# A change to a kernel

A Trainium2 kernel in Tile. Each change is traced through the code before it is run; then its result is given, and at the end why.

## The inputs

From the reference program:

~~~python
D_MODEL = 1024
BATCH = 1
SEQ = 512
DEPTH = 2
GRID_W = 64
CTX_LEN = 256
A_GROUPS = 4
A_GROUP_DIM = 128
A_WIDTH = A_GROUPS * A_GROUP_DIM
B_WIDTH = 512
CONV_WIDTH = 31
CONV_PAD = (CONV_WIDTH - 1) // 2
AB_IN = A_WIDTH + 2 * B_WIDTH
AB_MIX = A_WIDTH + B_WIDTH
C_HEADS = 4
C_KV_HEADS = 2
C_GROUP = C_HEADS // C_KV_HEADS
C_HEAD_DIM = 128
C_WIDTH = C_HEADS * C_HEAD_DIM
C_KV_WIDTH = C_KV_HEADS * C_HEAD_DIM
D_HEADS = 4
D_NOPE = 128
D_ROPE = 64
D_V = 128
Q_LORA = 384
KV_LORA = 256
D_WIDTH = D_HEADS * D_V
CD_IN = C_WIDTH + 2 * C_KV_WIDTH + Q_LORA + KV_LORA + D_ROPE
CD_SPLITS = [C_WIDTH, C_WIDTH + C_KV_WIDTH, C_WIDTH + 2 * C_KV_WIDTH,
             C_WIDTH + 2 * C_KV_WIDTH + Q_LORA, C_WIDTH + 2 * C_KV_WIDTH + Q_LORA + KV_LORA]
CD_MIX = C_WIDTH + D_WIDTH
Q_BLOCK = 128
ROPE_THETA = 10000.0
N_GROUPS = 4
EXPERTS_PER_GROUP = 8
N_EXPERTS = N_GROUPS * EXPERTS_PER_GROUP
TOP_K = 2
EXPERT_FF = 512
EXPERT_BLOCK = 128
N_MOD = 6
RMS_EPS = 1e-6
DEPTH_2 = 1
def setup_inputs(seed=0):
    out = dict(first_inputs(seed))
    for name, value in second_inputs(seed + 1).items():
        if name != "x":
            out[name + "_2"] = value
    return out
def setup_inputs(seed=0):
    import zlib
    import numpy as np
    out = dict(_drawn_inputs(seed))
    spreads = {}
    factors = {'ctx': 4.233,
     'norm_mix_g': 3.633,
     'conv_b': 6.257,
     'conv_norm_g': 4.451,
     'q_norm_g': 8.0,
     'k_norm_g': 8.0,
     'cq_norm_g': 8.0,
     'ckv_norm_g': 8.0,
     'w_uq': 2.687,
     'router_grp_b': 5.963,
     'router_exp_b': 7.002,
     'norm_ffn1_2': 2.935,
     'norm_mix_2': 4.056,
     'cmp_pe_k_2': 8.0,
     'cmp_pe_v_2': 3.309,
     's5_a_re_2': 64.0,
     's5_a_im_2': 17.019,
     's5_log_dt_2': 20.285,
     's5_b_re_2': 29.726,
     's5_b_im_2': 32.011,
     's5_c_re_2': 31.025,
     's5_c_im_2': 31.909,
     's5_b_glu_2': 64.0,
     'norm_ffn2_2': 3.22,
     'norm_ple_2': 52.584}
    for name, (base, spread) in spreads.items():
        noise = np.random.default_rng([zlib.crc32(name.encode()), seed]).standard_normal(out[name].shape)
        drawn = base * np.exp(spread * noise) if base else spread * noise
        out[name] = jnp.asarray(drawn.astype(out[name].dtype))
    for name, factor in factors.items():
        out[name] = (out[name] * factor).astype(out[name].dtype)
    return out
~~~

## The kernel

This version passes the check below. Parts that the changes do not touch are left out, as marked.

~~~python
from contextlib import ExitStack
from itertools import chain
import numpy as np
import concourse.bass as bass
import concourse.tile as tile
import concourse.bacc as bacc
from concourse import mybir
from concourse.bass_utils import run_bass_kernel_spmd
DT = mybir.dt
F32 = DT.float32
F32R = DT.float32r
BF = DT.bfloat16
# ... lines 13 to 17 left out
L, CL, T, D = 512, 256, 768, 1024
KD = 8
CH = 1024
EPS = 1e-6
AX = mybir.AxisListType
NE = 32
NX = 15
FIRST = (2, 2)
MANY = (8, 4)
Q_LORA, KV_LORA = 384, 256
BIG = 1 << 20
SEGS = [(0, 512), (512, 256)]
class Split:
    def __init__(self, hi, lo):
        self.hi, self.lo = hi, lo
    def __getitem__(self, ix):
        return Split(self.hi[ix], self.lo[ix])
class Tiles:
    def __init__(self, n, first):
        self.n, self.parts = n, [first]
# ... lines 38 to 42 left out
class Kernel:
    def __init__(self, tc, A):
        self.tc, self.nc, self.A = tc, tc.nc, A
        self.n = 0
        self.live = []
        self.fenced, self.behind, self.last_raw, self.in_turn = 0, [], None, False
        self.pe_turn, self.pe_last = False, None
    def uid(self, s):
        self.n += 1
        return f"{s}_{self.n}"
    def spread(self, g):
        if g is not None and next(g, self) is not self:
            self.live.append(g)
    def tick(self):
        self.live = [g for g in self.live if next(g, self) is not self]
# ... lines 58 to 71 left out
    def split_tile(self, pool, shape, tag, bufs=None):
        kw = {} if bufs is None else {"bufs": bufs}
        return Split(pool.tile(shape, F32R, name=self.uid(tag + "h"), tag=tag + "h", **kw),
                     pool.tile(shape, F32R, name=self.uid(tag + "l"), tag=tag + "l", **kw))
    def turn_of(self, rings):
        at = rings[0][2][0] % sum(r[1] for r in rings)
        rings[0][2][0] += 1
        for pool, n, _, *tag in rings:
            if at < n:
                return (pool, *tag)
            at -= n
    def raw(self, src, queue=None):
        pool, *tag = self.turn_of(self.rings)
        t = pool.tile([128, CH], F32, name=self.uid("raw"), tag=(tag or ["raw"])[0])
# ... lines 86 to 91 left out
        with ExitStack() as st:
            ins = self.behind.pop(0) if self.behind else None
# ... lines 94 to 110 left out
    def fence(self):
        self.fenced = 3
    def blocks(self, src):
        total = src.shape[1]
        for o in range(0, total, CH):
            n = min(CH, total - o)
            w = self.weight(src[:, o:o + n])
            for b in range(0, n, 128):
                yield w[:, b:b + 128]
# ... lines 120 to 125 left out
        mm(ps, a.hi, b.hi, start=start, stop=False)
        mm(ps, a.hi, b.lo, start=False, stop=False)
        mm(ps, a.lo, b.hi, start=False, stop=stop)
# ... lines 129 to 132 left out
        return self.psum.tile([128, 512], F32, name=self.uid("ps"), tag=tag, bufs=self.banks[tag])
    def linear(self, blocks, X, kt, nt, segs, evac, lead=0, prek=None, each=None):
        nt = list(nt)
        while nt:
            ns, nt = (nt[:lead], nt[lead:]) if lead else (nt[:1], nt[1:])
            pss = [[self.bank() for _ in segs] for _ in ns]
# ... lines 139 to 146 left out
            lead = 0
# ... lines 148 to 163 left out
        ps = self.bank(tag)
# ... lines 165 to 179 left out
    def rows(self, r, q, tag="mm"):
        nc, n = self.nc, q.shape[-1]
        for o in range(0, n, 4):
# ... lines 183 to 185 left out
            nc.scalar.activation(r[:, 128 * o:128 * (o + c)], ps[:, :128 * c], AF.Copy)
    def normed(self, dst, k, x, r, segs, gains, shifts, pool):
        nc = self.nc
        t = pool.tile([128, x.shape[-1]], F32, name=self.uid("nt"), tag="tmp", bufs=2)
        for i, (o, c) in enumerate(segs):
            s = slice(o, o + c)
            nc.vector.scalar_tensor_tensor(t[:, s], x[:, s], gains[i], r[:, s], op0=ALU.mult, op1=ALU.mult)
            hi, lo = dst.hi[:, k, s], dst.lo[:, k, s]
            if shifts is None:
                nc.scalar.activation(hi, t[:, s], AF.Copy)
                nc.vector.tensor_tensor(lo, t[:, s], hi.bitcast(F32), ALU.subtract)
            else:
                nc.scalar.activation(hi, t[:, s], AF.Identity, bias=shifts[i])
                nc.vector.scalar_tensor_tensor(lo, t[:, s], shifts[i], hi.bitcast(F32),
                                               op0=ALU.add, op1=ALU.subtract)
    def gained(self, dst, k, x, gain):
        self.nc.scalar.activation(dst.hi[:, k], x, AF.Copy, scale=gain)
        self.nc.vector.scalar_tensor_tensor(dst.lo[:, k], x, gain, dst.hi[:, k].bitcast(F32), op0=ALU.mult, op1=ALU.subtract)
    def setup(self, ctx):
        tc, nc, A = self.tc, self.nc, self.A
# ... lines 206 to 209 left out
        self.wrings = [(pool("wsp", 3), 3, [0])]
# ... lines 211 to 220 left out
        self.gcol = cst.tile([128, 10, 8], F32, name="gcol")
        nc.gpsimd.dma_start(self.gcol, A["gcol"])
# ... lines 223 to 230 left out
        for l, n in enumerate(FIRST):
# ... lines 232 to 237 left out
    def right(self, name):
        st = ExitStack()
        return st, st.enter_context(self.tc.tile_pool(name=self.uid(name), bufs=1, side="right", reuse_waits="tile"))
    def open_x(self, ctx, n):
        st, self.xp = self.right("xp")
# ... lines 243 to 249 stand in the diff
    def load_x(self):
        self.X = self.xp.tile([128, KD, T], F32, name="X", tag="X")
        for k in range(KD):
            self.nc.sync.dma_start(self.X[:, k], self.A["xT"][:, k])
    def mod_start(self, pool):
        nc, A = self.nc, self.A
# ... lines 256 to 268 left out
    def mod_parts(self, l, a, b, step=1):
# ... lines 270 to 272 left out
        ps = self.bank("mod")
        for i, n in enumerate(ns):
# ... lines 275 to 281 left out
            yield
        t = self.mp.tile([128, 512], F32, name=self.uid("modt"), tag="fold")
        nc.scalar.activation(t, ps, AF.Copy)
        p2 = self.bank()
        for b in range(4):
            nc.tensor.matmul(p2[:, 2 * m * b:2 * m * b + 2 * m], t[:, 128 * b:128 * b + 128], self.sel[:, :2 * m],
                             start=True, stop=True)
        v = lambda u: u[:, l].rearrange("p (n b) j -> p b n j", b=4)[:, :, a:a + step * (m - 1) + 1:step]
        nc.vector.tensor_tensor(v(self.mod), p2[:, :8 * m].rearrange("p (b n j) -> p b n j", b=4, j=2),
# ... lines 291 to 295 left out
    def gain(self, pool, l, part, g, ks=slice(0, 8)):
        n = ks.stop - ks.start
        t = pool.tile([128, n, 2], F32, name=self.uid("gain"))
        self.nc.vector.scalar_tensor_tensor(t, self.mod[:, l, part * 8 + ks.start:part * 8 + ks.stop], 1.0,
                                            self.gcol[:, g, ks].unsqueeze(2).to_broadcast([128, n, 2]),
                                            op0=ALU.add, op1=ALU.mult)
        return t
    def conv(self, pool, groups, taps, out, U, cw, cb, ready):
        nc, V = self.nc, self.nc.vector
        n = 0
        w = U.shape[2] - 30
        for g in groups:
            while ready[0] <= g:
                yield
# ... lines 310 to 334 left out
    def mixer0(self):
        tc, nc, A = self.tc, self.nc, self.A
        V = nc.vector
        with ExitStack() as st:
# ... lines 339 to 398 left out
            W = self.blocks(A["w_in_ab"])
# ... lines 400 to 440 left out
            W = self.blocks(A["w_out_ab"])
            W = chain([next(W) for _ in range(16)], W)
# ... lines 443 to 469 left out
        V = self.nc.vector
        tt = v.shape[1]
        m = pool.tile([128, tt], F32, name=name + "m")
        V.tensor_reduce(m, v, axis=AX.X, op=ALU.max)
# ... lines 474 to 478 left out
        V.tensor_reduce(i, t, axis=AX.X, op=ALU.min)
# ... lines 480 to 483 left out
        nc, V = self.nc, self.nc.vector
# ... lines 485 to 489 left out
        ps = self.bank()
# ... lines 491 to 496 left out
    def router(self, l, lt, pool, p2, n_tok):
        nc = self.nc
        V = nc.vector
        tt = n_tok // 128
# ... lines 501 to 512 left out
        m1, i1, o1 = self.first_max(pool, es, 8, "a")
        V.scalar_tensor_tensor(es, o1, -1e30, es, op0=ALU.mult, op1=ALU.add)
        m2, i2, o2 = self.first_max(pool, es, 8, "b")
        ex = mk("ex", tt)
# ... lines 517 to 529 left out
        ps = self.bank()
# ... lines 531 to 536 left out
        V.tensor_reduce(rg, eg, axis=AX.X, op=ALU.add)
        V.reciprocal(rg, rg)
        den = mk("den", tt)
        V.tensor_scalar(den, ex, 1.0, None, op0=ALU.add)
# ... lines 541 to 551 left out
        V.tensor_reduce(pos, ox, axis=AX.X, op=ALU.add)
# ... lines 553 to 555 left out
    def places(self, l, pool, tt):
        V = self.nc.vector
        oh, pos, _, cnt = self.choice
# ... lines 559 to 565 left out
        V.tensor_reduce(rank, gt, axis=AX.X, op=ALU.add)
        oxr, rk = mk("ox", tt, 2, NE), mk("rk", tt, 2)
        V.tensor_tensor(oxr, oh, rank.unsqueeze(1).unsqueeze(1).to_broadcast([128, tt, 2, NE]), ALU.mult)
        V.tensor_reduce(rk, oxr, axis=AX.X, op=ALU.add)
        g, gi, odd, slot = mk("g", tt, 2), mk("gi", 2, tt, 2, dt=I32), mk("odd", 2, tt, 2), mk("slot", tt, 2)
        V.tensor_scalar(g, rk, float(n1), 0.0, op0=ALU.subtract, op1=ALU.max)
# ... lines 572 to 583 left out
        V.scalar_tensor_tensor(g, g, 128.0, pos, op0=ALU.add, op1=ALU.is_le)
        V.scalar_tensor_tensor(slot, odd[:, 0], 64.0, pos, op0=ALU.mult, op1=ALU.add)
        V.scalar_tensor_tensor(slot, g, float(BIG), slot, op0=ALU.mult, op1=ALU.add)
# ... lines 587 to 589 left out
        V = self.nc.vector
# ... lines 591 to 595 left out
        V.tensor_reduce(f, gt, axis=AX.X, op=ALU.add)
# ... lines 597 to 602 left out
        V.scalar_tensor_tensor(self.cap, self.cap, 128.0, light, op0=ALU.add, op1=ALU.add)
# ... lines 604 to 612 left out
        V = nc.vector
        tt = n_tok // 128
        n, m = rhs.shape[-1] // 3, rhs.shape[-1]
        ps = self.bank()
# ... lines 617 to 633 left out
        nc, V = self.nc, self.nc.vector
# ... lines 635 to 645 left out
        V.tensor_tensor_scan(pos, one, ok, 0.0, op0=ALU.mult, op1=ALU.add)
# ... lines 647 to 655 left out
        at = f("xat", 1)
        V.memset(at, 0.0)
        self.more = (lst, xl, at)
    def overflow(self, l, n_tok, h2d, Yd, p2, x):
        tc, nc = self.tc, self.nc
        V = nc.vector
        tt = n_tok // 128
        lst, xl, at = self.more
        oh, pos, v3, _ = self.choice
        nb = nc.values_load(xl[:, 0:1], min_val=0, max_val=NX)
# ... lines 666 to 706 left out
    eys = 2
    ahead = (24, 24)
    def moe(self, l, n_tok, fg, side_work):
        tc, nc, A = self.tc, self.nc, self.A
        V = nc.vector
        X = self.X
        tt = n_tok // 128
        segs = [s for s in SEGS if s[0] < n_tok]
        h2d = self.dram.tile([n_tok, D], F32, name=f"h2d{l}")
        Yd = self.dram.tile([2 * n_tok, D], F32, name=f"yd{l}")
        with ExitStack() as st:
# ... lines 718 to 721 left out
            with ExitStack() as st1:
                self.rings.append((st1.enter_context(tc.tile_pool(name=f"raw{l}", bufs=self.more_raw[l], reuse_waits="tile")), self.more_raw[l], None))
                wsp, n = self.wrings[0][:2]
                self.rings += [(wsp, n, None, "wh"), (wsp, n, None, "wl")]
                with ExitStack() as st2:
                    p2 = st2.enter_context(tc.tile_pool(name=f"moeh{l}", bufs=1, reuse_waits="tile"))
# ... lines 728 to 776 left out
                    def token_major():
                        for t in range(tt):
                            i = 0 if t < 4 else 1
                            for b in range(2):
                                hr = p2.tile([128, 512], F32, name=self.uid("hr"), tag="hr", bufs=self.hrs)
# ... lines 782 to 786 left out
                                if self.xshift is not None:
                                    nc.scalar.activation(hr, ps, AF.Copy, scale=q[:, t:t + 1])
                                elif 2 * t + b < self.quick:
                                    V.scalar_tensor_tensor(hr, ps, q[:, t:t + 1], sh, op0=ALU.mult, op1=ALU.add)
                                else:
                                    nc.scalar.activation(hr, ps, AF.Copy, scale=q[:, t:t + 1])
                                    nc.gpsimd.tensor_tensor(hr, hr, sh, ALU.add)
                                put_back.append(nc.sync.dma_start(h2d[128 * t:128 * t + 128, 512 * b:512 * b + 512], hr).ins)
                    self.router(l, lt, pool, p2, n_tok)
                    oh, pos, v3, _ = self.choice
                    n1 = FIRST[l] + MANY[l]
                    nb = 1 + MANY[l] + (NE - n1) // 2
                    def lists(name, one_hot, place, bufs):
                        n = one_hot.shape[-1]
                        rhs = p2.tile([128, tt, 2, 3 * n + n % 2], F32R, name=name + "rhs")
# ... lines 802 to 806 left out
                        return self.slots(pool, p2, place, rhs, n_tok, name, bufs)
                    one, place, none = [p2.tile([128, tt, 2], F32, name=x) for x in ("fone", "fplace", "fnone")]
# ... lines 809 to 814 left out
                    self.behind = [None] * self.ahead[l] + put_back[1::2]
                    with tc.issue_after(self.tok_last):
                        placed = self.places(l, p2, tt)
                    later = lists("s", *placed, 4)
                    self.order_list(l, pool, p2)
                    srow, stok, swt = [lambda b, x=x, y=y: y[:, b - 1:b] if b else x for x, y in zip(first, later)]
                turn = [0]
                for i in range(nb - 1 - MANY[l]):
# ... lines 823 to 826 left out
                with ExitStack() as st2:
                    p2 = st2.enter_context(tc.tile_pool(name=f"moee{l}", bufs=1, reuse_waits="tile"))
                    xg = [xg0] + [p2.tile([128, D], F32, name=f"xg{i}") for i in (1, 2)]
                    ex = []
                    self.in_turn = True
                    def start(e):
                        x = xg[e % 3]
                        nc.gpsimd.indirect_dma_start(
                            out=x, out_offset=None, in_=h2d,
                            in_offset=bass.IndirectOffsetOnAxis(ap=stok(turn[e]), axis=0),
                            bounds_check=n_tok - 1, oob_is_err=False)
                        ex.append(self.expert(p2, l, [self.ranked_expert(l, r) for r in ranks(turn[e])], x))
                        next(ex[e])
                    def put(e, y):
                        ysc.append(nc.gpsimd.indirect_dma_start(
                            out=Yd, out_offset=bass.IndirectOffsetOnAxis(ap=srow(turn[e]), axis=0),
                            in_=y, in_offset=None, bounds_check=2 * n_tok - 1, oob_is_err=False))
                        for s in ysc[:-1]:
                            tc.declare_no_dep(ysc[-1].ins, s.ins, reason="distinct rows")
                    toks = self.acc[:, :n_tok]
# ... lines 847 to 853 stand in the diff
                            V.scalar_tensor_tensor(YS.lo[:, o], pss[b], w, YS.hi[:, o].bitcast(F32), op0=ALU.mult, op1=ALU.subtract)
                        tokf = p2.tile([128, 1], F32, name=self.uid("tokf"), tag="tokf", bufs=2)
# ... lines 856 to 867 stand in the diff
                    def add_rows():
                        Yv = Yd.rearrange("(t p j) d -> t p j d", p=128, j=2)
                        ys = []
                        for t in range(tt):
                            ys.append(p2.tile([128, 2, D], F32, name=self.uid("yr"), tag="yr", bufs=2))
                            nc.gpsimd.dma_start(ys[t], Yv[t])
                        yield
                        for t, y in enumerate(ys):
                            V.tensor_tensor(y[:, 0], y[:, 0], y[:, 1], ALU.add)
                            for b in range(2):
# ... lines 878 to 881 left out
                                for k in range(4):
                                    xs = X[:, 4 * b + k, 128 * t:128 * t + 128]
                                    V.scalar_tensor_tensor(xs, ps[:, 128 * k:128 * k + 128], self.mcol(l, 5, 4 * b + k, 0 if t < 4 else 1),
# ... lines 885 to 891 stand in the diff
                    nc.gpsimd.memset(xg[2], 0.0)
                    for e in range(nb):
                        if e == 0:
                            with tc.issue_after(last.ins), tc.issue_after(after_q):
                                next(ex[e])
                        else:
                            if e == own[1]:
                                self.hook, self.pe_turn = (1, rows), True
                            next(ex[e])
                        if e + 1 < nb:
                            start(e + 1)
# ... lines 903 to 910 stand in the diff
                                if e == own[0]:
                                    next(rows)
                        next(ex[e])
                        if e == 2:
                            with tc.issue_after(self.split_last):
                                self.extra(pool)
                            z = p2.tile([128, 2, D], F32, name="zero", tag="yr", bufs=2)[:, 0]
                            nc.gpsimd.memset(z, 0.0)
                            for i in own:
                                put(i, z)
                        if e == self.pause:
                            self.overflow(l, n_tok, h2d, Yd, p2, xg[(e + 2) % 3])
                            self.pe_last = None
# ... lines 924 to 936 stand in the diff
                        self.pe_turn = False
                        return adds
                    sums = [self.bank() for _ in segs]
                    x2 = []
                    for k in adds:
                        if k % 2 == 0:
                            x2 += list(p2.tile([128, 2, D], F32, name=self.uid("x2"), tag="yr", bufs=2).rearrange("p a b -> a p b"))
# ... lines 944 to 956 stand in the diff
        if self.hook:
            for _ in range(self.hook[0]):
                next(self.hook[1], None)
    def pe(self, f, *a, **kw):
        with ExitStack() as st:
            if self.pe_turn and self.pe_last:
                st.enter_context(self.tc.issue_after(self.pe_last))
            i = f(*a, **kw).ins
        self.pe_last = i
        return i
    def group_sums(self, banks, lhs, xs, segs, j):
        for ps, (o, c) in zip(banks, segs):
            for g, x in enumerate(xs):
                self.pe(self.nc.tensor.matmul, ps[32 * g:32 * g + 32, :c], lhs(4 * j + g), x[:, o:o + c], start=j == 0, stop=j == 1,
                        tile_position=(0, 32 * g))
    def group_cols(self, pool, banks, segs, m, ps, tag, bufs):
        nc = self.nc
        sel = pool.tile([128, m], F32, name="qsel")
        for i in range(m):
# ... lines 976 to 985 stand in the diff
        return w.rearrange("(p k) f -> p k f", p=128)
    def expert(self, pool, l, es, x, queue=None):
        nc = self.nc
        mm = lambda *a, **kw: self.pe(nc.tensor.matmul, *a, **kw)
        XT = pool.tile([128, KD, 128], F32, name=self.uid("xt"), tag="xt", bufs=2)
        xv = x.rearrange("p (d k) -> p k d", k=KD)
        for b in range(2):
# ... lines 993 to 996 left out
            if self.xshift is not None:
                self.split_last = nc.vector.tensor_tensor(d, v, self.xshift[:, 4 * b:4 * b + 4].unsqueeze(2).to_broadcast([128, 4, 128]),
                                                          ALU.add).ins
            elif b:
                self.split_last = nc.vector.tensor_copy(d, v).ins
            else:
                nc.scalar.activation(d, v, AF.Copy)
        yield
        parts = [(slice(0, 128), {})] if len(es) == 1 else [(slice(c, c + 64), {"tile_position": (0, c)}) for c in (0, 64)]
        h = pool.tile([128, 512], F32, name=self.uid("eh"), tag="eh", bufs=2)
        for name in ("exp_w_gate", "exp_w_up"):
            ps = self.bank()
            wv = [self.ew(name, l, e) for e in es]
            for c in range(4):
                ws = [self.raw(v[:, 2 * c:2 * c + 2], queue) for v in wv]
                for k in range(2):
                    for (s, kw), w in zip(parts, ws):
                        mm(ps[s], XT[:, 2 * c + k, s], w[:, 512 * k:512 * k + 512],
                           start=c == 0 and k == 0, stop=c == 3 and k == 1, **kw)
                self.hooked()
# ... lines 1017 to 1020 left out
            yield
        HT = pool.tile([128, 4, 128], F32, name=self.uid("ht"), tag="ht", bufs=2)
        ps = self.bank("tp")
# ... lines 1024 to 1027 left out
        pss = [self.bank("dn") for _ in range(2)]
        wv = [self.ew("exp_w_down", l, e) for e in es]
        for k in range(4):
            ws = [self.raw(v[:, k], queue) for v in wv]
# ... lines 1032 to 1037 stand in the diff
        for b in range(2):
            self.nc.scalar.activation(y[:, 512 * b:512 * b + 512], pss[b], AF.Copy, scale=wt)
        return y
    def rope_into(self, pool, x, cos, sin, half, tag="sw"):
        nc = self.nc
        sw = pool.tile([128, L], F32, name=self.uid("sw"), tag=tag, bufs=2)
        for b in range(0, 128, half):
            nc.scalar.activation(sw[b:b + half], x[b ^ half:(b ^ half) + half], AF.Copy)
# ... lines 1046 to 1048 left out
    def part_norm(self, pool, xs, gains, width):
# ... lines 1050 to 1052 left out
        for i, x in enumerate(xs):
# ... lines 1054 to 1066 left out
    def attention(self, ctx, sums):
        tc, nc, A = self.tc, self.nc, self.A
        V = nc.vector
        X = self.X
# ... lines 1071 to 1073 left out
        with ExitStack() as st:
            pa = st.enter_context(tc.tile_pool(name="at", bufs=1, reuse_waits="tile"))
            new_k = lambda tag="kc", bufs=2, p=pa: self.split_tile(p, [128, T], tag, bufs)
            new_v = lambda tag="vc", bufs=2, p=pa: self.split_tile(p, [128, 6, 128], tag, bufs)
            K2, V2 = [new_k() for _ in range(2)], [new_v() for _ in range(2)]
            CQ = self.split_tile(pa, [128, 3, L], "cq")
            CKV = self.split_tile(pa, [128, 2, T], "ckv")
            KR = self.split_tile(pa, [128, T], "kr")
            hg = pa.tile([128, 7], F32, name="hg")
            nc.gpsimd.dma_start(hg, A["hgain"])
            with ExitStack() as s2:
# ... lines 1085 to 1087 left out
                self.rows(r, self.rsq(sums[:, 0], D))
                ga = self.gain(ph, 1, 1, 1)
                H = self.split_tile(ph, [128, KD, T], "H")
# ... lines 1091 to 1093 left out
                W = self.blocks(A["w_in_cd"])
# ... lines 1095 to 1197 left out
            with ExitStack() as s2:
# ... lines 1199 to 1205 left out
                self.X = X = self.xp.tile([128, 12, L], F32, name="X", tag="X")
# ... lines 1207 to 1211 left out
                self.linear(self.blocks(A["w_out_cd"]), MS, KD, range(8), [(0, L)], res, lead=2,
                            prek=lambda k: self.split(MS[:, k], M[:, k]))
    def attend(self, pool, dst, scale, qk, V):
        nc = self.nc
        for hf in range(2):
            PT = self.split_tile(pool, [128, 6, 256], "pt", 3)
            for t in range(2):
# ... lines 1219 to 1221 left out
                for i in range(2):
                    ops = qk(qs, slice(384 * i, 384 * i + 384))
                    for j, (a, b) in enumerate(ops):
# ... lines 1225 to 1231 left out
                nc.scalar.activation(P, P, AF.Copy, scale=mx[:, 3:4])
# ... lines 1233 to 1243 left out
    def norm_rows(self, dst):
        q = self.rsq(self.acc_sums(L), D)
        self.rows(dst, q)
        return q
    def right_h(self, ctx):
        st, pool = self.right("hp")
        ctx.callback(st.close)
        return self.split_tile(pool, [128, KD, L], "H")
    late = 4
    def final_rows(self, dst, dst2, sums):
        V = self.nc.vector
        s = self.small.tile([128, 2, 4], F32, name="fs")
        V.tensor_copy(s, sums[:, :8].rearrange("p (t m) -> p m t", m=2))
        r1 = self.rsq(s[:, 0], D)
        t = self.small.tile([128, 4], F32, name="fr")
        V.tensor_tensor(t, s[:, 1], r1, ALU.mult)
        V.tensor_tensor(t, t, r1, ALU.mult)
        r2 = self.rsq(t, D)
        V.tensor_tensor(r2, r2, r1, ALU.mult)
        self.rows(dst2, r2)
        self.rows(dst, r1)
    def ffn(self, g, w13, w2, adds=None):
        tc, nc, A, X = self.tc, self.nc, self.A, self.X
        V = nc.vector
        with ExitStack() as st:
            self.psums(st, **(dict(mm=8) if adds is None else dict(mm=5, tp=2, sm=1)))
            pool = st.enter_context(tc.tile_pool(name=self.uid("ffn"), bufs=1, reuse_waits="tile"))
            H = self.right_h(st)
            G = Tiles(16, self.split_tile(pool, [128, 16, L], "G"))
            r = self.acc[:, :L]
            gn = self.gcol[:, g]
            sl = ExitStack()
            if adds is not None:
# ... lines 1277 to 1283 stand in the diff
                nc.gpsimd.tensor_tensor(gs[:, :, 1], self.gcol[:, 4], self.gcol[:, 4], ALU.mult)
                sums = self.bank("sm")
                squares = []
            pend = {}
            def made(k):
                next(adds)
                self.gained(H, k, X[:, k, :L], gn[:, k:k + 1])
                x2 = lead.tile([128, L], F32, name=self.uid("x2"), tag="x2", bufs=4)
                nc.scalar.activation(x2, X[:, k, :L], AF.Square)
# ... lines 1293 to 1303 stand in the diff
                self.gained(H, k, X[:, k, :L], gn[:, k:k + 1])
                if k == self.late:
                    self.norm_rows(r)
            def each(n):
                if n == 0 and adds is not None:
# ... lines 1309 to 1318 stand in the diff
                    V.tensor_tensor(s, ps, r, ALU.mult)
                    nc.scalar.activation(s, s, AF.Silu)
                    pend[0] = s
                else:
                    s = pend[0]
# ... lines 1324 to 1333 stand in the diff
                    self.drain()
            else:
                self.linear(W, H, KD, range(2, 32), [(0, L)], evac)
            G.more(self.split_tile(st.enter_context(tc.tile_pool(name=self.uid("ffn"), bufs=1, reuse_waits="tile")), [128, 6, L], "G2"))
            self.linear(W, H, KD, range(32, 44), [(0, L)], evac)
# ... lines 1339 to 1341 left out
            self.linear(self.blocks(A[w2]), G, 22, range(8), [(0, L)], res)
    def cmul(self, orr, oi, ar, ai, br, bi, t, eng=None):
        tt = (eng or self.nc.vector).tensor_tensor
# ... lines 1345 to 1351 left out
        nc, V = self.nc, self.nc.vector
# ... lines 1353 to 1356 left out
        V.tensor_scalar(k, y, 1.4426950408889634, 12582912.0, op0=ALU.mult, op1=ALU.add)
# ... lines 1358 to 1365 left out
        V.tensor_scalar(k, k, 127.0, None, op0=ALU.add)
        V.tensor_copy(ki, k)
        V.tensor_scalar(ki, ki, 23, None, op0=ALU.logical_shift_left)
# ... lines 1369 to 1373 left out
        nc, V = self.nc, self.nc.vector
# ... lines 1375 to 1394 left out
    def s5_params(self):
        nc, A, p = self.nc, self.A, self.s5p
        V = nc.vector
# ... lines 1398 to 1400 left out
        are, aim = par[:, 0], par[:, 1]
# ... lines 1402 to 1405 left out
        ex = self.exp_exact(p, x2, "ex")
# ... lines 1407 to 1415 left out
        V.tensor_tensor(pw[:, 0, 1], ex[:, 0], co[:, 0], ALU.mult)
        V.tensor_tensor(pw[:, 1, 1], ex[:, 0], si[:, 0], ALU.mult)
# ... lines 1418 to 1425 left out
        yield
# ... lines 1427 to 1443 left out
        yield
# ... lines 1445 to 1451 left out
        for m in range(1, 6):
            yield
# ... lines 1454 to 1462 left out
    def s5_tables(self, pool):
        nc = self.nc
        V, P = nc.vector, nc.gpsimd
# ... lines 1466 to 1476 left out
        P.memset(Bd, 0.0)
        for h in range(2):
# ... lines 1479 to 1484 stand in the diff
            f = lambda i: pw[:, i, :, t4].rearrange("p k t -> p t k").unsqueeze(3).to_broadcast([128, 4, 9, 16])
            g = lambda i: bc[:, 2 + i, t4].unsqueeze(2).to_broadcast([128, 4, 9, 16])
            self.cmul(VV[:, 0], VV[:, 1], g(0), g(1), f(0), f(1), tv, P)
# ... lines 1488 to 1493 stand in the diff
            ps = self.bank()
            for i in range(2):
# ... lines 1496 to 1499 left out
            nc.scalar.activation(KA[:, 112:], ps[:, :128], AF.Copy)
            nc.sync.dma_start(kd[q], KA)
            yield
            for hf in range(2):
                ts = slice(4 * q + 2 * hf, 4 * q + 2 * hf + 2)
                WT = mk("WT", 2, 2, 8, 16)
# ... lines 1506 to 1511 stand in the diff
                    for t in range(2):
                        c = 256 * i + 128 * t
                        nc.tensor.transpose(ps[:, c:c + 128], WT[:, i, t].rearrange("p j i -> p (j i)"), self.ident)
                WO = mk("WO", 512)
                nc.scalar.activation(WO, ps, AF.Copy)
                nc.sync.dma_start(wd[q, :, hf], WO)
    def s5(self, pool, U, YT):
        tc, nc = self.tc, self.nc
        V, P, D = nc.vector, nc.gpsimd, nc.sync
# ... lines 1521 to 1534 left out
        yield
        for q in range(4):
# ... lines 1537 to 1548 left out
            nc.scalar.activation(R.rearrange("p i t c -> p (i t c)"), ps, AF.Copy)
            yield
# ... lines 1551 to 1557 left out
            yield
# ... lines 1559 to 1564 left out
            for h in range(2):
                r = slice(64 * h, 64 * h + 64)
                nc.scalar.activation(S[r, :, :, h, 1:].rearrange("p i t c -> p (i t) c"),
                                     sn[r].rearrange("p i t c -> p (i t) c"), AF.Copy)
            yield
# ... lines 1570 to 1585 left out
        nc, V, P = self.nc, self.nc.vector, self.nc.gpsimd
# ... lines 1587 to 1602 left out
        self.nc.scalar.activation(dst.hi, src, AF.Copy, scale=f)
        self.nc.vector.scalar_tensor_tensor(dst.lo, src, f, dst.hi.bitcast(F32), op0=ALU.mult, op1=ALU.subtract)
    def s5_out(self, pool, YT, MS):
        nc, V = self.nc, self.nc.vector
        YS = self.split_tile(pool, [128, 4, L], "ys")
# ... lines 1608 to 1617 left out
        nc, A = self.nc, self.A
        V = nc.vector
# ... lines 1620 to 1636 left out
        nc, A = self.nc, self.A
        V = nc.vector
        ps = self.bank("cp")
# ... lines 1640 to 1648 left out
        ps = self.bank("cp")
# ... lines 1650 to 1653 left out
        ps = self.bank("cp")
# ... lines 1655 to 1667 left out
    def mixer2(self):
        tc, nc, A = self.tc, self.nc, self.A
        V = nc.vector
        X = self.X
        ud = self.dram.tile([512, 512], F32, name="ud")
        with ExitStack() as st:
            with ExitStack() as s1:
# ... lines 1675 to 1686 left out
                with ExitStack() as s2:
# ... lines 1688 to 1722 left out
                    W = self.blocks(A["w_in_2"])
# ... lines 1724 to 1732 left out
                    pss = [self.bank() for _ in range(4)]
# ... lines 1734 to 1770 left out
        V = self.nc.vector
# ... lines 1772 to 1813 left out
        V, mm = nc.vector, nc.tensor.matmul
# ... lines 1815 to 1881 left out
        tc, nc, A = self.tc, self.nc, self.A
        V = nc.vector
        X = self.X
# ... lines 1885 to 1917 left out
    def run(self):
        tc = self.tc
        with ExitStack() as ctx:
# ... lines 1921 to 1926 left out
            adds = self.moe(1, L, 3, self.s5_params())
# ... lines 1928 to 1946 left out
def arrays(i):
    f = np.float32
    a = {}
    xt = np.concatenate([i["x"][0], i["ctx"][0]], axis=0).T
# ... lines 1951 to 2056 left out
def kernel(**inputs):
    a = arrays(inputs)
    nc = bacc.Bacc("TRN2", target_bir_lowering=False, num_devices=1)
    A = {k: nc.dram_tensor(k, v.shape, F32, kind="ExternalInput").ap() for k, v in a.items()}
    A["out_0_dram"] = nc.dram_tensor("out_0_dram", (128, KD, L), F32, kind="ExternalOutput").ap()
# ... lines 2062 to 2066 left out
~~~

## The check

Each version is built for the chip and then run in the instruction-level simulator with its race detector on. The run must end, and the outputs must be finite and agree with the reference within bounds. A version can fail by a data race, a semaphore race, a deadlock, NaN or inf, wrong values, a read of memory that it has not written, or a refusal by the build. The simulator fills memory that was never written with NaN and refuses most reads of bytes that still belong to an earlier tile. Tile gives a tile its slot at its first write; tiles of one tag take their slots in the order in which the code first writes them, while other ready work may be reordered; a deadlock over slots is found when the kernel is built. The race detector takes semaphore waits and drains, with what follows from them, as order. Queue order serves between TensorE's matmuls and transposes, except in the row-tile case below; on another engine it does not order a compute instruction's write after an earlier compute instruction's read, whatever the distance. It also counts as data races, when nothing orders them, two engines on one PSUM bank and 32-partition quadrant, reads included; two matmuls from different row tiles of one tiling mode into one bank and quadrant; and two Pool instructions in which different Q7 cores both read or both write the same 16 partitions, the cores being counted from each operand's start partition. A wait on an engine's compute instruction covers its earlier compute instructions. Most reads of SBUF or PSUM bytes last written under another tensor's name are refused, padding included.

## Change 1, to the kernel above

~~~diff
--- before.py
+++ after.py
@@ -243,7 +243,8 @@
         s2, p = self.right("rt")
         self.rwg = p.tile([128, n, KD, 36], F32, name="rwg")
         self.rwc = p.tile([128, n, 36], F32, name="rwc")
-        self.own = p.tile([128, L], F32R, name="own") if n == 1 else None
+        self.own = p.tile([128, L], F32R, name="own", tag="own") if n == 1 else None
+        self.rtp = p
         st.callback(s2.close)
         self.close_x, self.close_rt = st.close, s2.close
         ctx.callback(st.close)
@@ -847,7 +848,12 @@
                     nc.gpsimd.iota(toks, pattern=[[1, n_tok]], base=0, channel_multiplier=0, allow_small_or_imprecise_dtypes=True)
                     def own_parts(e, pss, own):
                         w = swt(turn[e])
-                        YS = self.split_tile(self.turn_of(self.wrings)[0] if is_last else p2, [128, CH], "w" if is_last else "ys", None if is_last else 1)
+                        if e == own[0]:
+                            YS = self.split_tile(p2, [128, CH], "ys", 1)
+                        elif len(segs) == 1:
+                            YS = self.split_tile(self.turn_of(self.wrings)[0], [128, CH], "w")
+                        else:
+                            YS = Split(*[p2.tile([128, CH], F32R, name=self.uid("ys"), tag="xt", bufs=2) for _ in (1, 2)])
                         for b in range(2):
                             o = slice(512 * b, 512 * b + 512)
                             nc.scalar.activation(YS.hi[:, o], pss[b], AF.Copy, scale=w)
@@ -856,12 +862,14 @@
                         V.tensor_copy(tokf, stok(turn[e]))
                         V.tensor_scalar(own, toks, tokf, None, op0=ALU.is_equal)
                         return YS, own
-                    def add_own(YS, own):
+                    def add_own(*blocks):
+                        parts = [(y, own) for YS, own in blocks for y in (YS.hi, YS.lo)]
                         for k in range(KD):
                             for i, (o, c) in enumerate(segs):
                                 ps = self.bank("tp")
-                                for j in (YS.hi, YS.lo):
-                                    self.pe(nc.tensor.matmul, ps[:, :c], j[:, 128 * k:128 * k + 128], own[:, o:o + c], start=j is YS.hi, stop=j is YS.lo)
+                                for j, (y, own) in enumerate(parts):
+                                    self.pe(nc.tensor.matmul, ps[:, :c], y[:, 128 * k:128 * k + 128], own[:, o:o + c],
+                                            start=j == 0, stop=j == len(parts) - 1)
                                 xs = X[:, k, o:o + c]
                                 V.scalar_tensor_tensor(xs, ps[:, :c], self.mcol(l, 5, k, i), xs, op0=ALU.mult, op1=ALU.add)
                             yield k
@@ -885,7 +893,6 @@
                                                            xs, op0=ALU.mult, op1=ALU.add)
                                 yield
                     own = range(nb - 2, nb)
-                    is_last = False
                     rows = add_rows()
                     start(0)
                     last = V.memset(xg[1], 0.0)
@@ -903,8 +910,7 @@
                         if e:
                             pss = next(ex[e - 1])
                             if e == own[1]:
-                                o1 = self.own or p2.tile([128, n_tok], F32R, name="own", tag="own")
-                                adds = add_own(*own_parts(e - 1, pss, o1))
+                                mine = own_parts(e - 1, pss, self.own or p2.tile([128, n_tok], F32R, name="own", tag="ey", bufs=self.eys))
                                 self.hook = (2 if tt > 4 else 1, rows)
                             else:
                                 put(e - 1, self.rows_of(p2, pss, swt(turn[e - 1])))
@@ -924,13 +930,17 @@
                         if e >= 4:
                             for _ in range(2):
                                 next(side_work, None)
-                    for _ in chain(rows, adds, side_work):
+                    for _ in chain(rows, side_work):
+                        pass
+                    later_adds = len(segs) == 1
+                    adds = add_own(mine) if later_adds else iter(())
+                    self.hook = (2, adds)
+                    pss = next(ex[nb - 1])
+                    for _ in adds:
                         pass
                     self.hook = None
-                    pss = next(ex[nb - 1])
-                    is_last = later_adds = len(segs) == 1
-                    o1 = self.own if later_adds else p2.tile([128, n_tok], F32R, name="own2", tag="own")
-                    adds = add_own(*own_parts(nb - 1, pss, o1))
+                    last = own_parts(nb - 1, pss, self.own or p2.tile([128, n_tok], F32R, name="own2", tag="ey", bufs=self.eys))
+                    adds = add_own(last) if later_adds else add_own(mine, last)
                     self.in_turn = False
                     del self.rings[1:]
                     if later_adds:
@@ -944,13 +954,12 @@
                         a = nc.scalar.activation(x2[k][:, :n_tok], X[:, k, :n_tok], AF.Square)
                         if k % 4 == 3:
                             self.group_sums(sums, lambda k: self.ones.to_broadcast([128, 32]), x2[k - 3:], segs, k // 4)
-                    self.tail = [a.ins]
-                    self.fence()
                     self.pe_turn = False
                     ps = self.bank()
-                    self.group_cols(p2, sums, segs, 1, ps, "eh", 2)
+                    a = self.group_cols(p2, sums, segs, 1, ps, "eh", 2)
                     s = self.cst.tile([128, 1, tt], F32, name=self.uid("sums"))
-                    V.tensor_copy(s[:, 0], ps[:, :tt])
+                    self.tail = [a, V.tensor_copy(s[:, 0], ps[:, :tt]).ins]
+                    self.fence()
         return s
     hook = None
     def hooked(self):
@@ -976,10 +985,11 @@
             nc.vector.tensor_reduce(sel[:, i:i + 1], self.ident[:, i:128:32], axis=AX.X, op=ALU.add)
         for b, (o, c) in zip(banks, segs):
             t = pool.tile([128, 512], F32, name=self.uid("qs"), tag=tag, bufs=bufs)
-            nc.scalar.activation(t[:, :c], b[:, :c], AF.Copy)
+            a = nc.scalar.activation(t[:, :c], b[:, :c], AF.Copy).ins
             for i in range(0, c, 128):
                 q = m * ((o + i) // 128)
                 nc.tensor.matmul(ps[:, q:q + m], t[:, i:i + 128], sel, start=True, stop=True)
+        return a
     def ew(self, name, l, e):
         w = self.A[name]
         w = w[l, e] if isinstance(e, int) else w[l, e].rearrange("a d f -> (a d) f")
@@ -1032,6 +1042,7 @@
             for b in range(2):
                 for (s, kw), w in zip(parts, ws):
                     mm(pss[b][s], HT[:, k, s], w[:, 512 * b:512 * b + 512], start=k == 0, stop=k == 3, **kw)
+            self.hooked()
         yield pss
     def rows_of(self, pool, pss, wt):
         y = pool.tile([128, D], F32, name=self.uid("ey"), tag="ey", bufs=self.eys)
@@ -1277,7 +1288,7 @@
                 lead = sl.enter_context(tc.tile_pool(name="ffnl", bufs=1, reuse_waits="tile"))
                 gn = lead.tile([128, KD], F32, name="gg")
                 V.tensor_tensor(gn, self.gcol[:, 4], self.gcol[:, 5], ALU.mult)
-                r0 = lead.tile([128, L], F32, name="r0")
+                r0 = []
                 gs = lead.tile([128, KD, 32], F32, name="gs")
                 nc.gpsimd.memset(gs, 0.0)
                 nc.gpsimd.memset(gs[:, :, 0], 1.0)
@@ -1293,11 +1304,15 @@
                 squares.append(x2)
             def summed(k):
                 if k % 4 == 3:
+                    self.pe_turn = True
                     self.group_sums([sums], lambda k: gs[:, k], squares[k - 3:k + 1], [(0, L)], k // 4)
+                    self.pe_turn = False
             def prek(k):
                 if adds is not None:
                     for j in ([0, 1] if k == 0 else [k + 1] if k + 1 < KD else []):
                         made(j)
+                    if k == KD - 1:
+                        ahead.extend(next(W) for _ in range(8))
                     if k:
                         summed(k - 1)
                     return
@@ -1309,10 +1324,13 @@
                     summed(KD - 1)
                     ps = self.bank("tp")
                     self.group_cols(lead, [sums], [(0, L)], 2, ps, "x2", 4)
-                    self.final_rows(r0, r, ps)
-                    for j in range(KD):
-                        x = X[:, j, :L]
-                        V.scalar_tensor_tensor(x, x, self.gcol[:, 4, j:j + 1], r0, op0=ALU.mult, op1=ALU.mult)
+                    r0.append(self.rtp.tile([128, L], F32, name="r0", tag="own"))
+                    self.final_rows(r0[0], r, ps)
+            def normed_x():
+                for j in range(KD):
+                    yield
+                    x = X[:, j, :L]
+                    V.scalar_tensor_tensor(x, x, self.gcol[:, 4, j:j + 1], r0[0], op0=ALU.mult, op1=ALU.mult)
             def evac(n, o, c, ps):
                 if n % 2 == 0:
                     s = pool.tile([128, L], F32, name=self.uid("fs"), tag="tmp", bufs=2)
@@ -1324,10 +1342,12 @@
                     V.tensor_tensor(s, ps, s, ALU.mult)
                     V.tensor_tensor(s, s, r, ALU.mult)
                     self.split(G[:, n // 2], s)
-            W = self.blocks(A[w13])
+            W, ahead = self.blocks(A[w13]), []
             self.linear(W, H, KD, range(2), [(0, L)], evac, lead=2, prek=prek, each=each)
             sl.close()
+            W = chain(ahead, W)
             if adds is not None:
+                self.spread(normed_x())
                 with ExitStack() as s1:
                     self.spread(self.s5_tables(s1.enter_context(tc.tile_pool(name="s5t", bufs=1, reuse_waits="tile"))))
                     self.linear(W, H, KD, range(2, 32), [(0, L)], evac)
@@ -1479,6 +1499,7 @@
             r = slice(64 * h, 64 * h + 64)
             P.tensor_copy(Bd[r, :, :, 16 * h:16 * h + 16], B[r])
         yield
+        yield
         for q in range(4):
             t4 = slice(4 * q, 4 * q + 4)
             VV = mk("VV", 2, 4, 9, 16)
@@ -1488,6 +1509,7 @@
             P.tensor_scalar(VV[:, 1], VV[:, 1], -1.0, None, op0=ALU.mult)
             for i in range(2):
                 nc.sync.dma_start(vd[q, :, 4 * i:4 * i + 4], VV[:, i, :, 1:9].rearrange("p t k o -> p t (k o)"))
+            yield
             yield
             KA = mk("KA", 240)
             P.memset(KA[:, :112], 0.0)
@@ -1506,6 +1528,7 @@
                 f = lambda i: pwr[:, i, :, ts].rearrange("p k t -> p t k").unsqueeze(3).to_broadcast([128, 2, 8, 16])
                 g = lambda i: B[:, i, ts].unsqueeze(2).to_broadcast([128, 2, 8, 16])
                 self.cmul(WT[:, 0], WT[:, 1], g(0), g(1), f(0), f(1), tv[:, 0:2, 0:8], P)
+                yield
                 yield
                 ps = self.bank()
                 for i in range(2):
~~~

### Trace

1. Hunks in order.
- open_x: `own` gets tag "own"; the pool is kept as `self.rtp`.
- own_parts: YS now comes from "ys", the weight ring "w", or two p2 tiles of tag "xt", bufs=2.
- add_own: takes several blocks; 2 or 4 matmuls accumulate per "tp" bank.
- `is_last` is removed.
- e == own[1]: `mine` is built but not added; its one-hot goes to tag "ey".
- After the loop: `adds` of mine run under the hook during the last down product (one segment), or are put off and merged (two segments).
- Tail: `self.tail` holds the ACT copy and the V copy of the sums, and the fence moves after them. group_cols returns `a`.
- Expert: `self.hooked()` inside the down loop.
- ffn: r0 moves to `rtp`, tag "own"; group_sums run with pe_turn; eight weight blocks are fetched ahead; normed_x becomes a generator; s5_tables has extra yields.

2. own_parts, name resolution. The header is a context line: `def own_parts(e, pss, own):`. The new test is `if e == own[0]:`. Which `own` is meant? The range `own = range(nb - 2, nb)` belongs to moe, but the parameter hides it. Inside, `own` is the one-hot tile, as `V.tensor_scalar(own, toks, tokf, ...)` and `return YS, own` confirm. So `own[0]` is a view of row 0 of a [128, n_tok] tile, and an integer compared with it is expected to be false. The "ys" branch is then never taken, on either call.

3. Layer 0, two segments. n_tok is T = 768, and `segs = [s for s in SEGS if s[0] < n_tok]` gives (0,512) and (512,256). `len(segs) == 1` is false, so both calls reach `Split(*[p2.tile([128, CH], F32R, ..., tag="xt", bufs=2) for _ in (1, 2)])`. Each tile has 1024 fp32 = 4096 bytes per partition, the size of an XT of 8x128 fp32. The size fits; the count is what matters.

4. Slots of "xt" by hand, calling them a and b. XT(nb-2) and XT(nb-1) hold one each, the second written when start(nb-1) runs during trip nb-2. In trip nb-1 the gate product runs, then `pss = next(ex[e - 1])`, then mine. mine.hi takes the slot of XT(nb-2), whose readers are done. mine.lo needs the slot of XT(nb-1), which the up matmuls of expert nb-1 still read, and these stand later in the code. Does that already close a cycle? The up matmuls write "mm" banks and need XT and raw weights, not mine. The hooked `rows` need VectorE, yet those instructions may be scheduled ahead of the waiting write. No cycle is shown here, only a wait.

5. After the loop, layer 0. `later_adds` is False, so `adds = iter(())` and nothing reads mine yet. `pss = next(ex[nb - 1])` gives the last down product. Then `last = own_parts(nb-1, ...)` again asks for two "xt" tiles. Slots a and b hold mine.hi and mine.lo. The next tile in order, last.hi, needs the slot of mine.hi; last.lo that of mine.lo.

6. When is mine.hi released? Its readers are traced in `adds = add_own(mine, last)`. parts = [mine.hi, mine.lo, last.hi, last.lo], each with its one-hot.
- k=0, i=0: bank "tp", matmul mine.hi with start, mine.lo, last.hi, last.lo with stop.
- k=0, i=1: the same with 256 columns.
- A middle trip, k=4, again reads mine.hi at columns 512:640.
- k=7 reads mine.hi at 896:1024; only then can mine.hi be freed.

7. Can all 16 reads of mine.hi precede the write of last.hi? They go through `self.pe`, and pe_turn was set True at own[1] and is cleared only after the sums. `issue_after(self.pe_last)` puts every matmul behind its predecessor, so k=7's mine.hi stands behind k=0's last.hi. That one waits for last.hi's ACT write, which waits for slot a, which waits for k=7's mine.hi. The cycle is closed.

8. Would the cycle vanish if pe_turn were off? Sixteen "tp" accumulations would have to be open, each bank freed only by `V.scalar_tensor_tensor(xs, ps...)` after last.lo. PSUM has 8 banks per partition, so this fails as well. The cycle holds on every schedule.

9. The one-hots of layer 0: tag "ey" with eys=2, 768 fp32 = 3072 bytes in a 4096-byte slot. mine's takes one, last's the other, and the earlier y tiles are freed by their scatters. Two live tiles fit two slots. Whether overflow asks for "ey" between them lies in left-out lines.

10. Layer 1, one segment. Both calls take the weight ring "w", three slots, for one Split each. mine is fully read by `for _ in adds: pass` before self.own is rewritten for last, so the reads precede the new write and Tile tracks them. While `self.rings` still holds "wh" and "wl", raw tiles share that ring; they are short-lived. No cycle is seen.

11. r0 under tag "own" of rtp: its first write is in final_rows, at each(0), after made(7) has drained the generator. The slot's earlier readers, the own matmuls, do not depend on r0. normed_x reads r0 after `r0.append`. Spread advances it once to its first yield, before any scaling of X. Where the last trips fall against the later users of X rests on left-out drain and tick lines.

12. `ahead.extend(next(W) for _ in range(8))` at k=7 draws one 1024-column chunk, 8 blocks. lead=2 drew blocks 0 and 1 of the first chunk; six more finish it and two come from the next. `chain(ahead, W)` keeps their order. group_cols binds `a` in every pass of a non-empty loop. These are harmless.

13. Weighing. The shadowed name sends both held blocks of layer 0 into two "xt" slots while four tiles must be live together. Every schedule meets this, and the builder meets it while allocating slots, before any simulation. A smaller chance is that comparing or indexing the tile raises an error instead, which would be a refusal. The forecast is a deadlock over slots found at build time.

Verdict before the run: it deadlocks (chance of passing: 4 in 100).

### Result

The version deadlocked.

~~~text
DeadlockException: Deadlock detected!
Tile raw_1234_6482 (needed by I-6483, InstDMACopy from kernel.py::97) is waiting for a slot of tag 'raw' of pool 'wraw' (bufs=5); all of that tag's slots are held by raw_1177_6019, raw_1199_6177, raw_1211_6266, raw_1217_6325, raw_1228_6414.
Tile ys_1124_5811 (needed by I-5813, InstActivation from kernel.py::859) is waiting for a slot of tag 'xt' of pool 'moee0' (bufs=2); all of that tag's slots are held by ys_1096_5688, ys_1097_5689.
If the tiles on a line above must be live at the same time, raise bufs= for their tag or give some of them another tag.
  line 2085, in kernel: with tile.TileContext(nc, schedule_with_timeline_sim=True) as tc:
~~~

## Trying a fix

Steps 2 and 5 to 7 hold: the parameter `own` hides the range, so ys_1096_5688 and ys_1097_5689 hold both slots of 'xt' in 'moee0' while ys_1124_5811 waits at I-5813. The first block must go to "ys"; testing `nb - 2` restores that.

~~~diff
--- before.py
+++ after.py
@@ -849,5 +849,5 @@
                     def own_parts(e, pss, own):
                         w = swt(turn[e])
-                        if e == own[0]:
+                        if e == nb - 2:
                             YS = self.split_tile(p2, [128, CH], "ys", 1)
                         elif len(segs) == 1:
~~~

In layer 0 the first block then sits in its own pair and only the last block takes the two slots of "xt", after both transposed inputs are read, so four tiles live together fit. The "ys" pair, 8192 bytes per partition, existed before the change. Layer 1 holds one weight slot across the tail. Risks remain in code the deadlock hid: the lifetime of `rtp` under r0, and the deferred scaling of X against left-out drains. A pass is more likely than not. Chance of passing: 77 in 100.

The patched version passed the check.

The run confirms that the patch cures the fault: the first block has its own slots, and no second deadlock or race showed. It adds no order and gives up no overlap or part of the change. It does not prove each hunk alone, and the patched version was not run on a chip. The parameter `own` still hides the range; renaming it in `own_parts` is another mend. What the try says of drains rests on left-out lines.

## Why change 1 failed

The deciding rule is Python's scoping: inside a helper, a parameter hides the outer name, whatever the outer name holds. Before the change the helper chose its tiles by `is_last` and indexed no `own`. The first block was also read out, in `chain(rows, adds, side_work)`, before the last block was written, so in layer 0 one pair of slots served both.

On a chip. The build stops while the instructions are being ordered, so no program exists and nothing reaches a chip.

The trace in hindsight. The forecast was right. Step 2 decided it by finding the hidden name, and steps 4 to 7 followed it to the cycle behind the message. The result settles step 2's doubt whether the comparison is quietly false, and step 13's that it might raise an error: the build went on to slot allocation. Step 9's doubt about `overflow` and step 11's about drain and tick rest on left-out lines, as both say; the patched version keeps those lines and passes. Step 12's block count is false, though the verdict does not rest on it: a block is 128 columns of a [128, CH] weight tile and serves one k of one output tile, so `range(2)` over `KD` = 8 takes 16 blocks, two whole chunks, not blocks 0 and 1 of the first. When `linear` draws them stands in left-out lines. The message does not test that count.

To carry over. When a change adds a test on an outer name inside a nested helper, check whether a parameter hides that name. Then count, for the branch really taken, how many tiles of the tag must be live until their last read against `bufs`.
